# A change to a kernel

A Trainium2 kernel in Tile. Each change is traced through the code before it is run; then its result is given, and at the end why.

## The inputs

From the reference program:

~~~python
D_MODEL = 1024
BATCH = 1
SEQ = 2048
DEPTH = 1
DEC_BATCH = 8
DEC_SEQ = 4
PAST_LEN = 16384
PAGE_SIZE = 128
N_META = 16
D_MIX = D_MODEL
D_BRANCH = D_MIX // 4
SSD_HEAD_DIM = 64
SSD_HEADS = D_BRANCH // SSD_HEAD_DIM
SSD_STATE = 64
SSD_GROUPS = 2
SSD_CONV = 4
SSD_CHUNK = 128
SSD_XBC = D_BRANCH + 2 * SSD_GROUPS * SSD_STATE
S5_GROUP = 16
S5_GROUPS = D_BRANCH // S5_GROUP
S5_STATE = 64
GDN_HEAD_DIM = 64
GDN_HEADS = D_BRANCH // GDN_HEAD_DIM
GDN_CONV = 4
GDN_CHUNK = 64
GDN_QKV = 3 * D_BRANCH
HG_HEAD_DIM = 64
HG_HEADS = D_BRANCH // HG_HEAD_DIM
HG_CHUNK = 64
_IN_SIZES = (D_BRANCH, SSD_XBC, SSD_HEADS,
             D_BRANCH, D_BRANCH,
             D_BRANCH, GDN_QKV, GDN_HEADS, GDN_HEADS,
             D_BRANCH, D_BRANCH, D_BRANCH, D_BRANCH)
D_IN = 8 * D_BRANCH + SSD_XBC + GDN_QKV + SSD_HEADS + 2 * GDN_HEADS
DN_ALPHA = (2 * DEPTH) ** 0.25
DN_BETA = (8 * DEPTH) ** -0.25
LN_EPS = 1e-5
RMS_EPS = 1e-6
L2_EPS = 1e-6
_first_inputs = setup_inputs
~~~

The reference program's inputs, by name, type and shape:

~~~text
x_prompt: float32 [1, 2048, 1024]
x_sample: float32 [8, 4, 1024]
state_ssd: float32 [1, 8, 4, 64, 64]
state_ssd_conv: float32 [1, 8, 3, 512]
state_s5_re: float32 [1, 8, 16, 64]
state_s5_im: float32 [1, 8, 16, 64]
state_gdn: float32 [1, 8, 4, 64, 64]
state_gdn_conv: float32 [1, 8, 3, 768]
state_hgrn: float32 [1, 8, 4, 64, 64]
meta_tokens: float32 [16, 1024]
ln_in_g: float32 [1024]
ln_in_b: float32 [1024]
w_in: float32 [1, 1024, 3340]
ssd_conv_w: float32 [1, 4, 512]
ssd_conv_b: float32 [1, 512]
ssd_dt_bias: float32 [1, 4]
ssd_a_log: float32 [1, 4]
ssd_d: float32 [1, 4]
ssd_norm_g: float32 [1, 4, 64]
s5_lam_re: float32 [1, 16, 64]
s5_lam_im: float32 [1, 16, 64]
s5_log_dt: float32 [1, 16]
s5_b_re: float32 [1, 16, 64, 16]
s5_b_im: float32 [1, 16, 64, 16]
s5_c_re: float32 [1, 16, 16, 64]
s5_c_im: float32 [1, 16, 16, 64]
s5_d: float32 [1, 16, 16]
s5_glu_w: float32 [1, 256, 256]
s5_glu_b: float32 [1, 256]
gdn_conv_w: float32 [1, 4, 768]
gdn_conv_b: float32 [1, 768]
gdn_a_log: float32 [1, 4]
gdn_dt_bias: float32 [1, 4]
gdn_norm_g: float32 [1, 4, 64]
hg_lb_raw: float32 [1, 256]
hg_norm_g: float32 [1, 4, 64]
w_out: float32 [1, 1024, 1024]
ln_g: float32 [1, 1024]
ln_b: float32 [1, 1024]
~~~

## The kernel

This version passes the check below. Parts that the changes do not touch are left out, as marked.

~~~python
import math
from contextlib import ExitStack
import concourse.bass as bass
import concourse.tile as tile
from concourse import mybir
from concourse.masks import make_identity
import concourse._compat as _compat
def _quiet(msg, *args, **kwargs):
    kwargs.pop("level", None)
_compat.warn_once_per_call_stack = _quiet
_compat.log.warn_once_per_call_stack = _quiet
try:
# ... lines 13 to 21 left out
PSUM = bass.MemoryType.PSUM
DRAM = bass.MemoryType.DRAM
MUL, ADD, SUB = ALU.mult, ALU.add, ALU.subtract
DM = 1024
SEQ = 2048
META = 16
DB = 8
DS = 4
TP = SEQ + META
NS = DB * DS
TT = TP + NS
NT = 17
NSEG = DB + 1
LN_EPS = 1e-5
# ... lines 36 to 42 stand in the diff
    0, 256, 768, 772, 1028, 1284, 1540, 2308, 2312, 2316, 2572, 2828, 3084)
def tw(t):
    return 128 if t < 16 else 48
def dap(ap, off, dims):
    return bass.AP(tensor=ap.tensor, offset=ap.offset + off, ap=[list(d) for d in dims])
class Kern:
    def __init__(self, tc, a, o):
        self.tc, self.nc, self.a, self.o = tc, tc.nc, a, o
        nc = tc.nc
# ... lines 52 to 57 stand in the diff
    def mm(self, out, lhsT, rhs, start=True, stop=True, **kw):
        self.PE.matmul(out, lhsT, rhs, start=start, stop=stop, **kw)
    def consts(self, cp, ps):
        nc, V, S, G = self.nc, self.V, self.S, self.G
# ... lines 62 to 67 left out
        G.affine_select(out=self.triu, in_=self.ones, compare_op=ALU.is_ge, fill=0.0,
                        base=0, pattern=[[1, 128]], channel_multiplier=-1)
        self.negm = cp.tile([128, 128], F32, name="negm")
        V.tensor_scalar(self.negm, self.triu, -1.0, 1e30, op0=ADD, op1=MUL)
        self.hsel = cp.tile([128, 2], F32, name="hsel")
# ... lines 73 to 79 left out
        G.affine_select(out=e9, in_=e9, compare_op=ALU.is_ge, fill=0.0,
                        base=-12, pattern=[[1, 48]], channel_multiplier=-4)
        G.affine_select(out=e9, in_=e9, compare_op=ALU.is_ge, fill=0.0,
                        base=15, pattern=[[-1, 48]], channel_multiplier=4)
        V.memset(e9[0:1, 0:16], 1.0)
        p = ps.tile([128, 512], F32, name="px")
# ... lines 86 to 88 left out
        p = ps.tile([128, 512], F32, name="px")
# ... lines 90 to 97 left out
        a, V = self.a, self.V
# ... lines 99 to 121 left out
        p = ps.tile([128, 512], F32, name="px")
# ... lines 123 to 126 left out
        self.cw = {}
# ... lines 128 to 148 left out
        p = ps.tile([128, 512], F32, name="px")
# ... lines 150 to 160 left out
    def ln_stats(self, pool, xt, n):
        V = self.V
        st = pool.tile([128, 2, 6], F32, name="lnst")
# ... lines 164 to 169 left out
        rs = pool.tile([128, 1], F32, name="lnrs")
        self.G.tensor_tensor(rs[:n], ve[:n], self.mhalf[:n, 0:1], ALU.pow)
        return mv, rs
    def load_norm_x(self, xp, sp, t, grow, brow):
        V, G = self.V, self.G
        n = tw(t)
        xt = xp.tile([128, DM], F32, name="xt")
        for r0, k, src in self.x_rows(t):
            self.ld(xt[r0:r0 + k], src)
        mv, rs = self.ln_stats(sp, xt, n)
        V.tensor_scalar(xt[:n], xt[:n], mv[:n, 0:1], rs[:n, 0:1], op0=SUB, op1=MUL)
        G.tensor_tensor(xt[:n], xt[:n], grow[:n], MUL)
# ... lines 182 to 198 stand in the diff
            for kk in range(4):
                raw = wp.tile([128, 2, 524], F32, name="wtr", bufs=2)
                for c0, src, n in ((0, C_UB, 256), (256, C_ID, 256), (512, C_DT, 4), (516, C_A, 4), (520, C_B, 4)):
                    self.ld(raw[:, :, c0:c0 + n],
                            w_in[0, 256 * kk:256 * kk + 256, src:src + n].rearrange("(k p) c -> p k c", p=128))
                S.copy(wth[:, 2 * kk:2 * kk + 2], raw)
                V.tensor_tensor(wtl[:, 2 * kk:2 * kk + 2], raw, wth[:, 2 * kk:2 * kk + 2].bitcast(F32), SUB)
            xh, xl = self.xh, self.xl
            for t in range(NT):
                n = tw(t)
                t0 = 128 * t
                xt = self.load_norm_x(xp, sp, t, grow, brow)
                self.st(self.xn_d[t0:t0 + n], xt[:n])
                for hf in range(2):
                    p = ps.tile([128, 512], F32, name="px")
                    pv = p.rearrange("p (k c) -> p k c", k=4)
# ... lines 215 to 220 left out
                pu = pj.tile([128, 512], F32, name="pj")
                pi = pj.tile([128, 512], F32, name="pj")
# ... lines 223 to 235 left out
    def gates(self, cp, sp, ps):
        V, S = self.V, self.S
        W = 12
        def T(w=8, name=None, pool=None):
# ... lines 240 to 246 left out
        S.activation(e, ab, AF.Exp, scale=-1.0)
# ... lines 248 to 258 left out
        V.scalar_tensor_tensor(p, p, 1.0, z, op0=ADD, op1=MUL)
        V.tensor_scalar(p, p, 2.0, None, op0=MUL)
# ... lines 261 to 270 left out
        b1 = T(4, "g_b1")
# ... lines 272 to 276 left out
        pa = ps.tile([128, 512], F32, name="px")
# ... lines 278 to 303 left out
        pc = ps.tile([128, 512], F32, name="px")
# ... lines 305 to 310 left out
        for i, (t0, k) in enumerate(((0, 8), (8, 8), (16, 1))):
            pt = ps.tile([128, 512], F32, name="px")
            self.tr(pt[:16 * k, 0:128], rw[:, t0:t0 + k, :].rearrange("p t c -> p (t c)"))
            rs = sp.tile([128, 128], F32, name="g_rs", bufs=2)
            V.tensor_copy(rs[:16 * k], pt[:16 * k, 0:128])
            self.st(self.rows_d[t0:t0 + k].rearrange("t c i -> (t c) i"), rs[:16 * k])
    def proj(self, c0):
        V, S, a = self.V, self.S, self.a
        raw = self.wp.tile([128, 8, 128], F32, name="wraw", bufs=1)
        self.ld(raw, a["w_in"][0, :, c0:c0 + 128].rearrange("(k p) c -> p k c", p=128))
        wh = self.wp.tile([128, 8, 128], F32R, name="wh")
        S.copy(wh, raw)
        wl = self.wp.tile([128, 8, 128], F32R, name="wl")
        V.tensor_tensor(wl, raw, wh.bitcast(F32), SUB)
        for nb, (t0, n) in enumerate(BLK):
            p = self.pj.tile([128, 512], F32, name="pj")
            i = 0
            for k in range(8):
                for w, x in ((wh, self.xh), (wh, self.xl), (wl, self.xh)):
# ... lines 330 to 368 stand in the diff
        V.tensor_scalar(r[:48, 16], pv[:48, 16], L2_EPS, None, op0=ADD)
        rf = r.rearrange("p t h -> p (t h)")
        G.tensor_tensor(rf, rf, self.mhalf[:, 0:2 * NT], ALU.pow)
        if scale != 1.0:
# ... lines 373 to 385 stand in the diff
        n = tw(t)
        d = pool.tile([128, nh, 128], F32, name=tag)
        self.ld(d[:n, :, :n], dap(self.rows_d, (t * 16 + rows0) * 128, [[0, n], [128, nh], [1, n]]))
        m = self.negm if t < 16 else self.negm_t
        G.tensor_tensor(d[:n, :, :n], d[:n, :, :n], m[:n, None, :n].to_broadcast([n, nh, n]), ADD)
        for h in range(nh):
            S.activation(d[:n, h, :n], d[:n, h, :n], AF.Exp, bias=self.nac[:n, t, rows0 + h:rows0 + h + 1])
        return d
    def c_pre(self, p, k, q):
        V = self.V
        for t in range(NT):
            n = tw(t)
            t0 = 128 * t
            dec = self.decay(self.fp, "cdec", t, 4 + 2 * p, 2)
            pks = []
            ma = self.fp.tile([128, 2, 2, 128], F32, name="cma")
            for h in range(2):
                pk = self.pk.tile([128, 2, 256], F32, name="pk")
# ... lines 404 to 413 left out
    def base_inv(self):
        V, G = self.V, self.G
        for bt in range(3):
            nchunk = 8 if bt < 2 else 1
            npar = 16 * nchunk if bt < 2 else 8
            big = self.rp.tile([128, BIG], F32, name="raw")
            D = big[:, 0:1024].rearrange("p (j i) -> p j i", j=32)
            T = big[:, 1024:2048].rearrange("p (i c) -> p i c", i=32)
            if bt < 2:
                for c in range(8):
                    for h in range(4):
                        self.ld(D[16 * c + 4 * h:16 * c + 4 * h + 4],
                                dap(self.ma_d[8 * bt + c], h * 128, [[32 * 1024 + 32, 4], [1024, 32], [1, 32]]))
            else:
                G.memset(big[:8, 0:1024], 0.0)
                for h in range(4):
                    self.ld(D[2 * h:2 * h + 1], dap(self.ma_d[16], h * 128, [[0, 1], [1024, 32], [1, 32]]))
                    self.ld(D[2 * h + 1:2 * h + 2, 0:16, 0:16],
                            dap(self.ma_d[16], h * 128 + 32 * 1024 + 32, [[0, 1], [1024, 16], [1, 16]]))
            G.memset(big[:npar, 1024:2048], 0.0)
            G.memset(big[:npar, 1024:2048:33], 1.0)
            tmp = self.fp.tile([128, 256], F32, name="bit", bufs=1)
            for j in range(31):
                m = 31 - j
                tv = tmp[:npar, 0:m * (j + 1)].rearrange("p (i c) -> p i c", i=m)
# ... lines 439 to 445 stand in the diff
            else:
                for h in range(4):
                    for j in range(2):
                        self.st(self.tb_d[j, 16, h, 0:2], big[2 * h:2 * h + 2, 1024 * j:1024 * j + 1024])
# ... lines 450 to 456 stand in the diff
        V, S, G = self.V, self.S, self.G
        def fn(z, p):
            S.activation(z, p, AF.Silu)
            if br != "B":
                V.tensor_scalar(z, z, self.gn[br][:, j:j + 1], None, op0=MUL)
        self.stream_out(c0 + 128 * j, [(fn, self.z_d["ABCD".index(br) * 2 + j])])
# ... lines 463 to 484 stand in the diff
                self.stream_out(C_QD + 128 * j, [(lambda z, p: S.activation(z, p, AF.Silu), self.qfk_d[j])])
            for j in range(2):
# ... lines 487 to 490 left out
                def fk(z, p):
                    S.activation(z, p, AF.Sigmoid, scale=-1.0)
# ... lines 493 to 496 left out
            for j in range(2):
                self.z_tile("D", j, C_ZD)
            for g, (i0, ni, op, os_) in enumerate(((0, 4, 3, 10), (4, 6, 7, 14))):
# ... lines 500 to 506 stand in the diff
    def exp_acc(self, pool, dst, x):
        V = self.V
        sh = list(dst.shape)
# ... lines 510 to 515 left out
        V.tensor_scalar(n, n, MAGIC, None, op0=ADD)
# ... lines 517 to 519 left out
        V.tensor_scalar(dst, r, 1.0 / 5040.0, None, op0=MUL)
        for k in (720.0, 120.0, 24.0, 6.0, 2.0, 1.0):
            V.scalar_tensor_tensor(dst, dst, 1.0 / k, r, op0=ADD, op1=MUL)
        V.tensor_scalar(dst, dst, 1.0, None, op0=ADD)
        V.tensor_scalar(n, n, 127.0, 8388608.0, op0=ADD, op1=MUL)
        V.tensor_copy(i, n)
        V.tensor_tensor(dst, dst, i.bitcast(F32), MUL)
    def b_setup(self, bp, tp, ps):
        V, S, G, a = self.V, self.S, self.G, self.a
        TWO_PI = 2.0 * math.pi
        def P(name):
            return bp.tile([128, 16], F32, name=name)
# ... lines 532 to 535 left out
        p = ps.tile([128, 512], F32, name="pb")
# ... lines 537 to 551 left out
        V.tensor_scalar(k, k, MAGIC, None, op0=ADD)
        V.tensor_scalar(k, k, -MAGIC, None, op0=ADD)
        r = P("br")
        c1 = 6.28125
        c2 = 0.0019350051879882812
# ... lines 557 to 563 left out
        V.tensor_scalar(m, r2, math.pi, None, op0=ALU.is_gt)
# ... lines 565 to 602 left out
        b1 = tp.tile([128, 16, 16], F32, name="bs_b1")
        b2 = tp.tile([128, 16, 16], F32, name="bs_b2")
# ... lines 605 to 621 left out
        for dst, n1, n2 in ((Xc, "s5_c_re", "s5_c_im"), (Yc, "s5_c_im", "s5_c_re")):
# ... lines 623 to 625 left out
            p = ps.tile([128, 512], F32, name="pb")
# ... lines 627 to 632 left out
        tw9 = tp.tile([128, 16, 9, 16], F32, name="bs_w9")
# ... lines 634 to 640 left out
        self.W1 = bp.tile([128, 16, 128], F32, name="W1")
        for gq in range(4):
            wt = tp.tile([128, 4, 8, 16], F32, name="bs_wt")
            wu = tp.tile([128, 4, 8, 16], F32, name="bs_wu")
            for g in range(4):
                gg = 4 * gq + g
                s8 = [128, 8, 16]
                V.tensor_tensor(wt[:, g], X[:, gg:gg + 1, :].to_broadcast(s8), self.rev(pr, gg).to_broadcast(s8), MUL)
                V.tensor_tensor(wu[:, g], Y[:, gg:gg + 1, :].to_broadcast(s8), self.rev(pi, gg).to_broadcast(s8), MUL)
            V.tensor_tensor(wt, wt, wu, ADD)
            p = ps.tile([128, 512], F32, name="pb")
# ... lines 652 to 659 stand in the diff
        for gq in range(4):
            p = ps.tile([128, 512], F32, name="pb")
# ... lines 662 to 672 stand in the diff
        vr, vi = P("bvr"), P("bvi")
        for _ in range(3):
# ... lines 675 to 677 left out
        self.cosT = bp.tile([128, 16, 65], F32, name="cosT")
        self.sinT = bp.tile([128, 16, 65], F32, name="sinT")
# ... lines 680 to 703 left out
        for dst, src in ((self.l8i, pi[:, 8]), (self.l4i, pi[:, 4])):
            V.tensor_copy(dst, src)
            V.tensor_scalar(dst[0:64], dst[0:64], -1.0, None, op0=MUL)
        self.H0 = bp.tile([128, 16], F32, name="bH0")
        V.memset(self.H0, 0.0)
        self.gw = bp.tile([128, 2, 256], F32, name="gluw")
# ... lines 710 to 712 left out
    def swap(self, dst, src):
        self.st(dst[0:64], src[64:128])
# ... lines 715 to 757 stand in the diff
                gp = 4 * hq + g
                for k in range(2):
                    for gh in range(2):
                        gg = 8 * gh + gp
                        o = p[64 * gh:64 * gh + 64, 128 * g:128 * g + 128]
                        if k == 0:
                            self.mm(o, U[:, gp, gh, :], self.Tz[:, gg], start=True, stop=False)
                        else:
                            self.mm(o, H[:, gg, 0:64], self.Pw[:, gg, 1:9].rearrange("p d q -> p (d q)"),
# ... lines 767 to 773 stand in the diff
                self.tr(p[:, 128 * i:128 * i + 128], Yg[:, 4 * iq + i].rearrange("p g q -> p (g q)"))
            pv = p.rearrange("p (i h c) -> p i h c", i=4, h=2)
            for gh in range(2):
                V.tensor_copy(y5[:, gh, :, 4 * iq:4 * iq + 4].rearrange("p c i -> p i c"), pv[:, :, gh, :])
# ... lines 778 to 784 stand in the diff
            for k in range(2):
                self.mm(p[:, 0:n], self.gw[:, k, 128 * e:128 * e + 128], y5[:, k, 0:n], start=(k == 0), stop=(k == 1))
            sg = tp.tile([128, 512], F32, name="b_sg")
# ... lines 788 to 802 stand in the diff
            self.tr(p[:, 18 * g:18 * g + 18], ug[:, g].rearrange("p j q -> p (j q)"))
        U = tp.tile([128, 16, 18], F32, name="b_Ut")
        S.copy(U, p[:, 0:288].rearrange("p (g c) -> p g c", g=16))
        p = ps.tile([128, 512], F32, name="pb")
        for g in range(16):
            self.mm(p[:, 18 * g:18 * g + 18], self.W1[:, g, :], U[:, g, :])
        Vt = tp.tile([128, 16, 18], F32, name="b_Vt")
        S.copy(Vt, p[:, 0:288].rearrange("p (g c) -> p g c", g=16))
# ... lines 811 to 813 left out
        p = ps.tile([128, 512], F32, name="pb")
# ... lines 815 to 820 left out
        def step(dst, src, w, lr, li, v):
            sh = [128, w, 16]
            self.swap(hs[:, 0:w], src)
            V.tensor_tensor(dst, src, lr[:, None, :].to_broadcast(sh), MUL)
            V.tensor_tensor(tm[:, 0:w], hs[:, 0:w], li[:, None, :].to_broadcast(sh), MUL)
            V.tensor_tensor(dst, dst, tm[:, 0:w], ADD)
            V.tensor_tensor(dst, dst, v.rearrange("p g c -> p c g"), ADD)
        step(H[:, 1:2], H[:, 0:1], 1, self.l8r, self.l8i, Vt[:, :, 0:1])
        step(H[:, 10:11], H[:, 1:2], 1, self.l8r, self.l8i, Vt[:, :, 1:2])
        fs = tp.tile([128, 8, 16], F32, name="b_fs")
        step(fs, H[:, 2:10], 8, self.l4r, self.l4i, Vt[:, :, 10:18])
        p = ps.tile([128, 512], F32, name="pb")
# ... lines 833 to 835 left out
        V.tensor_copy(so[:16, 0], p[:16, 0:128])
        V.tensor_copy(so[:, 1], p[:, 128:256])
# ... lines 838 to 844 stand in the diff
                gg = 4 * gq + g
                o = p[:10, 128 * g:128 * g + 128]
                self.mm(o, U[:, gg, 0:10], self.Tz[:, gg], start=True, stop=False)
                self.mm(o, H[:, 0:10, gg], self.Pw[:, gg, 1:9].rearrange("p d q -> p (d q)"), start=False, stop=True)
            S.activation(Yg[:, :, 4 * gq:4 * gq + 4, :].rearrange("p i g q -> p g i q"),
                         p[:10].rearrange("p (g i q) -> p g i q", g=4, i=8), AF.Gelu_apprx_tanh)
        y5 = tp.tile([128, 2, 48], F32, name="b_y5t")
        p = ps.tile([128, 512], F32, name="pb")
        for i in range(8):
            for gh in range(2):
                q = 10 * (2 * i + gh)
                self.tr(p[:, q:q + 10], Yg[:, i, 8 * gh:8 * gh + 8, :].rearrange("p g q -> p (g q)"))
        pv = p[:, 0:160].rearrange("p (i h c) -> p i h c", i=8, h=2)
# ... lines 858 to 861 left out
    def ep_load(self, t):
        n = tw(t)
        ep = self.tp.tile([128, 4, 128], F32, name="ep")
        for h in range(2):
            self.ld(ep[64 * h:64 * h + 64, :, :n],
                    dap(self.rows_d, (t * 16 + 8 + h) * 128, [[0, 64], [256, 4], [1, n]]))
        return ep
    def a_chunk(self, t, ep, y6):
        V, S, G = self.V, self.S, self.G
        tp, n, t0 = self.tp, tw(t), 128 * t
# ... lines 872 to 874 left out
        L = self.decay(tp, "a_L", t, 0, 4)
        p = self.pa.tile([128, 512], F32, name="pa")
# ... lines 877 to 883 left out
        bt = tp.tile([128, 128], F32, name="a_bt")
        S.copy(bt[:n], p[:n, 256:384])
        scs = [self.pa.tile([128, 512], F32, name="pa") for _ in range(2)]
# ... lines 887 to 891 left out
        p = self.pa.tile([128, 512], F32, name="pa")
# ... lines 893 to 911 left out
            p = self.pa.tile([128, 512], F32, name="pa")
# ... lines 913 to 932 left out
                p = self.pa.tile([128, 512], F32, name="pa")
# ... lines 934 to 940 left out
    def c_chunk(self, t, ep, y6):
        V, S, G = self.V, self.S, self.G
        tp, n, t0 = self.tp, tw(t), 128 * t
# ... lines 944 to 957 left out
        if not tail:
# ... lines 959 to 962 left out
            v1 = [self.pc.tile([128, 4, 32], F32, name="pc") for _ in range(2)]
            v1s = tp.tile([128, 4, 32], F32, name="c_v1")
            for h in range(4):
                for b in range(2):
                    lo, hi = slice(64 * b, 64 * b + 32), slice(64 * b + 32, 64 * b + 64)
                    self.mm(v1[b][hi, h], MT[lo, h, hi], Tc[lo, h], tile_position=(64 * b, 64 * b + 32))
            for b in range(2):
                hi = slice(64 * b + 32, 64 * b + 64)
                S.copy(v1s[hi], v1[b][hi])
            x1 = [self.pc.tile([128, 4, 32], F32, name="pc") for _ in range(2)]
            for h in range(4):
                for b in range(2):
                    lo, hi = slice(64 * b, 64 * b + 32), slice(64 * b + 32, 64 * b + 64)
                    self.mm(x1[b][lo, h], v1s[hi, h], N[hi, h, hi], tile_position=(64 * b + 32, 64 * b))
            for b in range(2):
                lo, hi = slice(64 * b, 64 * b + 32), slice(64 * b + 32, 64 * b + 64)
                S.copy(N[lo, :, hi], x1[b][lo])
            p = self.pc.tile([128, 512], F32, name="pc")
# ... lines 981 to 985 left out
            p = self.pc.tile([128, 512], F32, name="pc")
# ... lines 987 to 991 left out
            p = self.pc.tile([128, 512], F32, name="pc")
# ... lines 993 to 1000 left out
        p = self.pc.tile([128, 512], F32, name="pc")
# ... lines 1002 to 1008 left out
        p = self.pc.tile([128, 512], F32, name="pc")
        rp = p[:, 0:256].rearrange("p (g d) -> p g d", g=2)
# ... lines 1011 to 1023 left out
        p = self.pc.tile([128, 512], F32, name="pc")
# ... lines 1025 to 1029 left out
        p = self.pc.tile([128, 512], F32, name="pc")
# ... lines 1031 to 1042 left out
            p2 = self.pc.tile([128, 512], F32, name="pc")
# ... lines 1044 to 1051 left out
            p = self.pc.tile([128, 512], F32, name="pc")
# ... lines 1053 to 1064 left out
    def tail_state(self, S9, kd, vflat, pool, tag, cdf):
        V, tp = self.V, self.tp
# ... lines 1067 to 1071 left out
        for g in range(2):
            for s3 in range(3):
# ... lines 1074 to 1079 left out
                pv = p[:, 0:384].rearrange("p (s d) -> p s d", s=3)
# ... lines 1081 to 1084 left out
    def d_group(self, t0c, nch, y6s):
        V, S, G = self.V, self.S, self.G
        tp = self.tp
# ... lines 1088 to 1090 left out
        t0 = 128 * t0c
# ... lines 1092 to 1105 left out
        p = self.pd.tile([128, 512], F32, name="pd")
        pv = p[:, 0:4 * nch].rearrange("p (c h) -> p c h", h=4)
# ... lines 1108 to 1120 left out
        while s < lim:
# ... lines 1122 to 1125 left out
            p = self.pd.tile([128, 512], F32, name="pd")
# ... lines 1127 to 1132 left out
            pa = p[:, 0:4 * nch * w].rearrange("p (a b r) -> p a b r", a=4 * nch, b=nb)
# ... lines 1134 to 1161 left out
            p = self.pd.tile([128, 512], F32, name="pd")
# ... lines 1163 to 1166 left out
            p = self.pd.tile([128, 512], F32, name="pd")
# ... lines 1168 to 1177 left out
                p = self.pd.tile([128, 512], F32, name="pd")
# ... lines 1179 to 1191 left out
                p2 = self.pd.tile([128, 512], F32, name="pd")
# ... lines 1193 to 1204 left out
    def final(self, t, y6):
        V, S, G, tp = self.V, self.S, self.G, self.tp
        n, t0 = tw(t), 128 * t
        sq = tp.tile([128, 6, 128], F32, name="f_sq")
        S.activation(sq[:, :, :n], y6[:, :, :n], AF.Square)
        p = self.pa.tile([128, 512], F32, name="pa")
        for i in range(6):
            self.mm(p[:n, 2 * i:2 * i + 2], sq[:, i, :n], self.hsel)
        r = tp.tile([128, 12], F32, name="f_r")
        if n < 128:
            V.memset(r, 1.0)
        V.tensor_scalar(r[:n], p[:n, 0:12], 1.0 / 64.0, RMS_EPS, op0=MUL, op1=ADD)
        G.tensor_tensor(r, r, self.mhalf[:, 0:12], ALU.pow)
        p = self.pa.tile([128, 512], F32, name="pa")
        self.tr(p[:12, 0:128], r)
        rs = tp.tile([12, 128], F32, name="f_rs")
        V.tensor_copy(rs, p[:12, 0:128])
        self.st(self.r_d[t], rs)
        R = tp.tile([128, 6, 128], F32, name="f_R")
        for h in range(2):
            self.ld(R[64 * h:64 * h + 64, :, :n], dap(self.r_d, t * 12 * 128 + h * 128, [[0, 64], [256, 6], [1, n]]))
        z = tp.tile([128, 6, 128], F32, name="f_z")
# ... lines 1227 to 1237 stand in the diff
        for half in range(2):
            h = op.tile([128, 8, 512], F32R, name=f"woh{half}")
            l = op.tile([128, 8, 512], F32R, name=f"wol{half}")
            for kk in range(4):
                raw = op.tile([128, 2, 512], F32, name="wor", bufs=1)
                self.ld(raw, a["w_out"][0, 256 * kk:256 * kk + 256, 512 * half:512 * half + 512]
                        .rearrange("(k p) c -> p k c", p=128))
                self.S.copy(h[:, 2 * kk:2 * kk + 2], raw)
                self.V.tensor_tensor(l[:, 2 * kk:2 * kk + 2], raw, h[:, 2 * kk:2 * kk + 2].bitcast(F32), SUB)
# ... lines 1247 to 1255 stand in the diff
        V.tensor_tensor(ml[:, :, :n], mx[:, :, :n], mh[:, :, :n].bitcast(F32), SUB)
        xt = self.xop.tile([128, DM], F32, name="xt")
        self.ld(xt[:n], self.xn_d[128 * t:128 * t + n])
        for half in range(2):
            wh, wl = self.wo[half]
            p = po.tile([128, 512], F32, name="po")
            i = 0
            for k in range(8):
                for l, w in ((mh, wh), (mh, wl), (ml, wh)):
                    self.mm(p[:n], l[:, k, :n], w[:, k, :], start=(i == 0), stop=(i == 23))
                    i += 1
            c = slice(512 * half, 512 * half + 512)
            V.scalar_tensor_tensor(xt[:n, c], xt[:n, c], ALPHA, p[:n], op0=MUL, op1=ADD)
        mv, rs = self.ln_stats(self.xop, xt, n)
        V.tensor_scalar(xt[:n], xt[:n], mv[:n, 0:1], rs[:n, 0:1], op0=SUB, op1=MUL)
        G.tensor_tensor(xt[:n], xt[:n], self.go[:n], MUL)
        G.tensor_tensor(xt[:n], xt[:n], self.bo[:n], ADD)
        yp, ys = self.o[0][0], self.o[1].rearrange("b s d -> (b s) d")
        if t == 0:
            self.st(yp[0:112], xt[16:128])
        elif t < 16:
            self.st(yp[128 * t - 16:128 * t + 112], xt)
        else:
            self.st(yp[2032:2048], xt[0:16])
            self.st(ys, xt[16:48])
    def chunk_setup(self, sp):
        V, G, a = self.V, self.G, self.a
# ... lines 1283 to 1304 left out
        V, G, a = self.V, self.G, self.a
# ... lines 1306 to 1327 left out
    def tail_store(self, br):
        o = self.o
        for g in range(2):
            for h in range(2):
# ... lines 1332 to 1336 left out
                self.st(o[op][0, 0, hd], src[:, 0])
                self.st(dap(o[os_], hd * 4096, [[64, 64], [16384, 8], [1, 64]]), src[:, 1:9])
    def run(self):
        tc, nc = self.tc, self.nc
        with ExitStack() as ctx:
            dr = ctx.enter_context(tc.tile_pool(name="dram", bufs=1, space=DRAM))
            cp = ctx.enter_context(tc.tile_pool(name="cp", bufs=1))
            self.u_d = dr.tile([TT, 256], F32, name="u_d")
            self.xn_d = dr.tile([TT, DM], F32, name="xn_d")
            self.v_d = dr.tile([TT, 256], F32, name="v_d")
            self.rows_d = dr.tile([NT, 16, 128], F32, name="rows_d")
            self.nrm_d = [dr.tile([NT, 2, 128], F32, name=f"nrm{i}") for i in range(4)]
            self.qkv_d = dr.tile([6, 128, TT], F32, name="qkv_d")
# ... lines 1350 to 1356 stand in the diff
            self.gat = cp.tile([128, NT, 12], F32, name="gat")
# ... lines 1358 to 1408 stand in the diff
                    self.tail_load(br)
                    if br == "C":
                        self.c_chunk(16, ep, y6)
                    elif br == "A":
                        self.a_chunk(16, ep, y6)
# ... lines 1414 to 1421 stand in the diff
        "s5_b_im", "s5_c_re", "s5_c_im", "s5_d", "s5_glu_w", "s5_glu_b", "gdn_conv_w", "gdn_conv_b", "gdn_a_log",
        "gdn_dt_bias", "gdn_norm_g", "hg_lb_raw", "hg_norm_g", "w_out", "ln_g", "ln_b"]
_OUTS = [((1, 2048, 1024), "float32"), ((8, 4, 1024), "float32"),
# ... lines 1425 to 1449 left out
~~~

## The check

Each version is built for the chip and then run in the instruction-level simulator with its race detector on. The run must end, and the outputs must be finite and agree with the reference within bounds. A version can fail by a data race, a semaphore race, a deadlock, NaN or inf, wrong values, a read of memory that it has not written, or a refusal by the build. The simulator fills memory that was never written with NaN and refuses most reads of bytes that still belong to an earlier tile. Tile gives a tile its slot at its first write; tiles of one tag take their slots in the order in which the code first writes them, while other ready work may be reordered; a deadlock over slots is found when the kernel is built.

## Change 1, to the kernel above

~~~diff
--- before.py
+++ after.py
@@ -36,7 +36,7 @@
 RMS_EPS = 1e-6
 L2_EPS = 1e-6
 ALPHA = 2.0 ** 0.25
-BLK = [(0, 420), (420, 420), (840, 420), (1260, 420), (1680, 416)]
+BLK = [(0, 512), (512, 512), (1024, 384), (1408, 384), (1792, 304)]
 RAWW = 3 + TP + 7 * DB
 BIG = 2176
 C_ZA, C_XBC, C_DT, C_ZB, C_UB, C_ZC, C_QKV, C_B, C_A, C_ZD, C_QD, C_FD, C_ID = (
@@ -52,6 +52,8 @@
         self.V, self.S, self.G, self.PE = nc.vector, nc.scalar, nc.gpsimd, nc.tensor
         self.ld = nc.sync.dma_start
         self.st = nc.sync.dma_start
+    def pool(self, name, bufs, **kw):
+        return self.tc.tile_pool(name=name, bufs=bufs, reuse_waits="tile", **kw)
     def tr(self, out, in_):
         n = in_.shape[0]
         self.PE.transpose(out, in_, self.ident[:n, :n])
@@ -182,17 +184,17 @@
         G.tensor_tensor(xt[:n], xt[:n], brow[:n], ADD)
         return xt
     def bcast_row(self, pool, src, name):
-        t = pool.tile([128, DM], F32, name=name)
+        t = pool.tile([128, DM], F32, name=name, bufs=1)
         self.ld(t, dap(src, 0, [[0, 128], [1, DM]]))
         return t
     def phase1a(self, sp, ps, pj):
         nc, V, S, G, a = self.nc, self.V, self.S, self.G, self.a
         with ExitStack() as ctx:
             tc = self.tc
-            wp = ctx.enter_context(tc.tile_pool(name="wt", bufs=1))
-            xp = ctx.enter_context(tc.tile_pool(name="xp", bufs=3))
-            grow = self.bcast_row(wp, a["ln_in_g"], "grow")
-            brow = self.bcast_row(wp, a["ln_in_b"], "brow")
+            xp = ctx.enter_context(self.pool("xp", 3))
+            grow = self.bcast_row(xp, a["ln_in_g"], "grow")
+            brow = self.bcast_row(xp, a["ln_in_b"], "brow")
+            wp = ctx.enter_context(self.pool("wt", 1))
             w_in = a["w_in"]
             wth = wp.tile([128, 8, 524], F32R, name="wth")
             wtl = wp.tile([128, 8, 524], F32R, name="wtl")
@@ -330,39 +332,43 @@
                     self.mm(p[:, 0:n], w[:, k, :], x[:, k, t0:t0 + n], start=(i == 0), stop=(i == 23))
                     i += 1
             yield nb, t0, n, p
-    def conv_tile(self, i, c0):
-        V, S = self.V, self.S
+    def conv_tile(self, i, c0, nrm=None):
+        V, S, G = self.V, self.S, self.G
         raw = self.rp.tile([128, BIG], F32, name="raw")
         V.memset(raw[:, 0:3], 0.0)
         sv = raw[:, 3 + TP:RAWW].rearrange("p (b k) -> p b k", k=7)
         V.tensor_copy(sv[:, :, 0:3], self.hist[:, i].rearrange("p (b k) -> p b k", k=3))
+        acc = self.rp.tile([128, RAWW], F32, name="acc")
+        w, b = self.cw[i]
+        if nrm is not None:
+            pv = self.ps.tile([128, 512], F32, name="px")[:, 0:2 * NT].rearrange("p (t h) -> p t h", h=2)
         for nb, t0, n, p in self.proj(c0):
             m = min(n, TP - t0)
             S.copy(raw[:, 3 + t0:3 + t0 + m], p[:, 0:m])
+            hi = t0 + n
             if m < n:
                 S.copy(sv[:, :, 3:7], p[:, m:n].rearrange("p (b k) -> p b k", k=4))
-        V.tensor_copy(self.cst[:, i, 0:3], raw[:, TP:TP + 3])
-        V.tensor_copy(self.cst[:, i, 3:27].rearrange("p (b k) -> p b k", k=3), sv[:, :, 4:7])
-        w, b = self.cw[i]
-        acc = self.rp.tile([128, RAWW], F32, name="acc")
-        L = RAWW - 3
-        S.activation(acc[:, 0:L], raw[:, 3:3 + L], AF.Identity, bias=b, scale=w[3])
-        for k in range(3):
-            V.scalar_tensor_tensor(acc[:, 0:L], raw[:, k:k + L], w[k], acc[:, 0:L], op0=MUL, op1=ADD)
-        tmp = self.fp.tile([128, NS], F32, name="cvt")
-        av = acc[:, TP + 3:TP + 3 + 7 * DB].rearrange("p (b k) -> p b k", k=7)
-        S.activation(tmp.rearrange("p (b k) -> p b k", k=4), av[:, :, 0:4], AF.Silu)
-        S.activation(acc[:, 0:TP], acc[:, 0:TP], AF.Silu)
-        V.tensor_copy(acc[:, TP:TT], tmp)
-        return raw, acc
-    def l2n(self, raw, acc, dst, scale, nd):
-        V, S, G = self.V, self.S, self.G
-        S.activation(raw[:, 0:TT], acc[:, 0:TT], AF.Square)
-        p = self.ps.tile([128, 512], F32, name="px")
-        pv = p[:, 0:2 * NT].rearrange("p (t h) -> p t h", h=2)
-        for t in range(NT):
-            n = tw(t)
-            self.mm(pv[:n, t], raw[:, 128 * t:128 * t + n], self.hsel)
+                hi = RAWW - 3
+            G.tensor_scalar(acc[:, t0:hi], raw[:, 3 + t0:3 + hi], w[3], b, op0=MUL, op1=ADD)
+            for k in range(3):
+                V.scalar_tensor_tensor(acc[:, t0:hi], raw[:, k + t0:k + hi], w[k], acc[:, t0:hi], op0=MUL, op1=ADD)
+            S.activation(acc[:, t0:t0 + m], acc[:, t0:t0 + m], AF.Silu)
+            if m < n:
+                V.tensor_copy(self.cst[:, i, 0:3], raw[:, TP:TP + 3])
+                V.tensor_copy(self.cst[:, i, 3:27].rearrange("p (b k) -> p b k", k=3), sv[:, :, 4:7])
+                tmp = self.fp.tile([128, NS], F32, name="cvt")
+                av = acc[:, TP + 3:TP + 3 + 7 * DB].rearrange("p (b k) -> p b k", k=7)
+                S.activation(tmp.rearrange("p (b k) -> p b k", k=4), av[:, :, 0:4], AF.Silu)
+                V.tensor_copy(acc[:, TP:TT], tmp)
+            if nrm is not None:
+                G.tensor_tensor(raw[:, t0:t0 + n], acc[:, t0:t0 + n], acc[:, t0:t0 + n], MUL)
+                for t in range(t0 // 128, (t0 + n + 127) // 128):
+                    self.mm(pv[:tw(t), t], raw[:, 128 * t:128 * t + tw(t)], self.hsel)
+        if nrm is not None:
+            self.l2n(raw, acc, pv, *nrm)
+        return acc
+    def l2n(self, raw, acc, pv, dst, scale, nd):
+        V, G = self.V, self.G
         r = self.fp.tile([128, NT, 2], F32, name="l2r")
         V.memset(r[:, 16], 1.0)
         V.tensor_scalar(r[:, 0:16], pv[:, 0:16], L2_EPS, None, op0=ADD)
@@ -373,13 +379,14 @@
             V.tensor_scalar(rf, rf, scale, None, op0=MUL)
         pt = self.ps.tile([128, 512], F32, name="px")
         self.tr(pt[:2 * NT, 0:128], rf)
-        rs = self.fp.tile([2 * NT, 128], F32, name="l2s")
+        rs = self.fp.tile([2 * NT, 128], F32, name="l2s", bufs=1)
         V.tensor_copy(rs, pt[:2 * NT, 0:128])
         self.st(nd.rearrange("t h i -> (t h) i"), rs)
         for h in range(2):
             self.ld(raw[64 * h:64 * h + 64, 0:128 * NT],
                     dap(nd, h * 128, [[0, 64], [256, NT], [1, 128]]))
-        V.tensor_tensor(acc[:, 0:TT], acc[:, 0:TT], raw[:, 0:TT], MUL)
+        for t0, n in BLK:
+            V.tensor_tensor(acc[:, t0:t0 + n], acc[:, t0:t0 + n], raw[:, t0:t0 + n], MUL)
         self.st(dst, acc[:, 0:TT])
     def decay(self, pool, tag, t, rows0, nh):
         S, G = self.S, self.G
@@ -439,7 +446,7 @@
                 G.tensor_tensor(tv, D[:npar, j, j + 1:32, None].to_broadcast([npar, m, j + 1]),
                                 T[:npar, j:j + 1, 0:j + 1].to_broadcast([npar, m, j + 1]), MUL)
                 G.tensor_tensor(T[:npar, j + 1:32, 0:j + 1], T[:npar, j + 1:32, 0:j + 1], tv, ADD)
-            V.tensor_copy(D[:npar], T[:npar].rearrange("p i c -> p c i"))
+            G.tensor_copy(D[:npar], T[:npar].rearrange("p i c -> p c i"))
             if bt < 2:
                 for j, src in ((0, big[:, 0:1024]), (1, big[:, 1024:2048])):
                     self.st(self.tb_d[j, 8 * bt:8 * bt + 8].rearrange("t h b e -> (t h b) e"), src)
@@ -450,7 +457,7 @@
     def stream_out(self, c0, outs):
         for nb, t0, n, p in self.proj(c0):
             for fn, dst in outs:
-                z = self.fp.tile([128, 420], F32, name="zs")
+                z = self.fp.tile([128, 512], F32, name="zs")
                 fn(z[:, 0:n], p[:, 0:n])
                 self.st(dst[:, t0:t0 + n], z[:, 0:n])
     def z_tile(self, br, j, c0):
@@ -463,22 +470,20 @@
     def phase1b(self, sp):
         tc, V, S, G, a = self.tc, self.V, self.S, self.G, self.a
         with ExitStack() as ctx:
-            self.wp = ctx.enter_context(tc.tile_pool(name="wp", bufs=2))
-            self.rp = ctx.enter_context(tc.tile_pool(name="rp", bufs=2))
-            self.fp = ctx.enter_context(tc.tile_pool(name="fp", bufs=2))
+            self.wp = ctx.enter_context(self.pool("wp", 2))
+            self.rp = ctx.enter_context(self.pool("rp", 2))
+            self.fp = ctx.enter_context(self.pool("fp", 2))
             for p in range(2):
-                rk, k = self.conv_tile(4 + 2 + p, C_QKV + 256 + 128 * p)
-                rq, q = self.conv_tile(4 + p, C_QKV + 128 * p)
-                self.l2n(rk, k, self.qkv_d[2 + p], 1.0, self.nrm_d[2 * p])
-                self.l2n(rq, q, self.qkv_d[p], 0.125, self.nrm_d[2 * p + 1])
+                k = self.conv_tile(6 + p, C_QKV + 256 + 128 * p, (self.qkv_d[2 + p], 1.0, self.nrm_d[2 * p]))
+                q = self.conv_tile(4 + p, C_QKV + 128 * p, (self.qkv_d[p], 0.125, self.nrm_d[2 * p + 1]))
                 self.z_tile("C", p, C_ZC)
                 self.z_tile("B", p, C_ZB)
                 self.c_pre(p, k, q)
             for j in range(2):
-                _, v = self.conv_tile(4 + 4 + j, C_QKV + 512 + 128 * j)
+                v = self.conv_tile(8 + j, C_QKV + 512 + 128 * j)
                 self.st(self.qkv_d[4 + j], v[:, 0:TT])
             for j in range(4):
-                _, v = self.conv_tile(j, C_XBC + 128 * j)
+                v = self.conv_tile(j, C_XBC + 128 * j)
                 self.st(self.xbc_d[j], v[:, 0:TT])
             self.base_inv()
             for j in range(2):
@@ -500,7 +505,7 @@
                 for i in range(ni):
                     p = self.ps.tile([128, 512], F32, name="px")
                     self.tr(p[:27, 0:128], self.cst[:, i0 + i])
-                    s = self.fp.tile([27, 128], F32, name="cso")
+                    s = self.fp.tile([128, 512], F32, name="zs")[:27, 0:128]
                     V.tensor_copy(s, p[:27, 0:128])
                     self.st(self.o[op][0, 0, :, 128 * i:128 * i + 128], s[0:3])
                     self.st(self.o[os_][0].rearrange("b k c -> (b k) c")[:, 128 * i:128 * i + 128], s[3:27])
@@ -652,8 +657,7 @@
             for g in range(4):
                 self.tr(p[:, 128 * g:128 * g + 128], wt[:, g].rearrange("p j q -> p (j q)"))
             S.copy(self.W1[:, 4 * gq:4 * gq + 4], p.rearrange("p (g n) -> p g n", g=4))
-        kp = tp.tile([16, 16, 256], F32, name="bs_kp")
-        G.memset(kp[:, :, 0:128], 0.0)
+        kp = tp.tile([16, 16, 128], F32, name="bs_w9")
         dd = tp.tile([16, 16, 16], F32, name="bs_dd")
         self.ld(dd, dap(a["s5_d"], 0, [[0, 16], [16, 16], [1, 16]]))
         V.tensor_tensor(dd, dd, self.ident[:16, None, :16].to_broadcast([16, 16, 16]), MUL)
@@ -662,11 +666,12 @@
             for g in range(4):
                 gg = 4 * gq + g
                 self.mm(p[:16, 128 * g:128 * g + 128], X[:, gg, :], self.Pw[:, gg, 0:8].rearrange("p d q -> p (d q)"))
-            S.copy(kp[:, 4 * gq:4 * gq + 4, 128:256], p[:16].rearrange("p (g n) -> p g n", g=4))
-        V.tensor_tensor(kp[:, :, 128:144], kp[:, :, 128:144], dd, ADD)
+            S.copy(kp[:, 4 * gq:4 * gq + 4], p[:16].rearrange("p (g n) -> p g n", g=4))
+        V.tensor_tensor(kp[:, :, 0:16], kp[:, :, 0:16], dd, ADD)
         self.Tz = bp.tile([128, 16, 128], F32, name="Tz")
+        G.memset(self.Tz, 0.0)
         for j in range(8):
-            self.st(self.Tz[16 * j:16 * j + 16], kp[:, :, 128 - 16 * j:256 - 16 * j])
+            self.st(self.Tz[16 * j:16 * j + 16, :, 16 * j:128], kp[:, :, 0:128 - 16 * j])
         ur, ui = P("bur"), P("bui")
         V.tensor_copy(ur, cs)
         V.tensor_copy(ui, sn)
@@ -715,43 +720,43 @@
         self.st(dst[64:128], src[0:64])
     def b_main(self, blk, bp, tp, ps):
         V, S, G = self.V, self.S, self.G
-        ut = tp.tile([128, 8, 128], F32, name="b_ut")
+        ut = tp.tile([128, 8, 128], F32, name="b1")
         for gh in range(2):
             self.ld(ut[64 * gh:64 * gh + 64],
                     dap(self.u_d, 512 * blk * 256 + 128 * gh, [[8 * 256, 64], [256, 8], [1, 128]]))
-        ug = tp.tile([128, 8, 8, 16], F32, name="b_ug")
+        ug = tp.tile([128, 8, 8, 16], F32, name="b2")
         V.tensor_copy(ug.rearrange("p g j q -> p j g q"), ut.rearrange("p j (g q) -> p j g q", q=16))
-        U = tp.tile([128, 8, 2, 64], F32, name="b_U")
+        U = tp.tile([128, 8, 2, 64], F32, name="b3")
         for hq in range(2):
             p = ps.tile([128, 512], F32, name="pb")
             for g in range(4):
                 gp = 4 * hq + g
                 self.tr(p[:, 128 * g:128 * g + 128], ug[:, gp].rearrange("p j q -> p (j q)"))
             S.copy(U[:, 4 * hq:4 * hq + 4], p.rearrange("p (g h c) -> p g h c", g=4, h=2))
-        Vt = tp.tile([128, 16, 64], F32, name="b_V")
+        Vt = tp.tile([128, 16, 64], F32, name="b4")
         for gh in range(2):
             p = ps.tile([128, 512], F32, name="pb")
             for gp in range(8):
                 self.mm(p[:, 64 * gp:64 * gp + 64], self.W1[:, 8 * gh + gp, :], U[:, gp, gh, :])
             S.copy(Vt[:, 8 * gh:8 * gh + 8], p.rearrange("p (g c) -> p g c", g=8))
-        Vs = tp.tile([128, 16, 64], F32, name="b_Vs")
+        Vs = tp.tile([128, 16, 64], F32, name="b5")
         self.swap(Vs, Vt)
-        d1 = tp.tile([128, 16, 65], F32, name="b_d1")
+        d1 = tp.tile([128, 16, 65], F32, name="b6")
         V.tensor_copy(d1[:, :, 0:1], self.H0[:, :, None])
         V.tensor_tensor(d1[:, :, 1:65], Vt, self.cosT[:, :, 1:65], MUL)
         G.tensor_tensor(Vs, Vs, self.sinT[:, :, 1:65], MUL)
         V.tensor_tensor(d1[:, :, 1:65], d1[:, :, 1:65], Vs, ADD)
-        Gt = tp.tile([128, 16, 65], F32, name="b_G")
+        Gt = tp.tile([128, 16, 65], F32, name="b4")
         V.tensor_tensor_scan(Gt.rearrange("p g c -> p (g c)"), self.rdec.rearrange("p g c -> p (g c)"),
                              d1.rearrange("p g c -> p (g c)"), 0.0, MUL, ADD)
-        Gs = tp.tile([128, 16, 65], F32, name="b_Gs")
+        Gs = tp.tile([128, 16, 65], F32, name="b5")
         self.swap(Gs, Gt)
         H = d1
         V.tensor_tensor(H, Gt, self.cosT, MUL)
         G.tensor_tensor(Gs, Gs, self.sinT, MUL)
         V.tensor_tensor(H, H, Gs, SUB)
         V.tensor_copy(self.H0[:, :, None], H[:, :, 64:65])
-        Yg = tp.tile([128, 8, 8, 16], F32, name="b_Yg")
+        Yg = tp.tile([128, 8, 8, 16], F32, name="b1")
         for hq in range(2):
             p = ps.tile([128, 512], F32, name="pb")
             for g in range(4):
@@ -767,7 +772,7 @@
                                     start=False, stop=True)
             S.activation(Yg[:, :, 4 * hq:4 * hq + 4, :].rearrange("p i g q -> p g i q"),
                          p.rearrange("p (g i q) -> p g i q", g=4, i=8), AF.Gelu_apprx_tanh)
-        y5 = tp.tile([128, 2, 64, 8], F32, name="b_y5")
+        y5 = tp.tile([128, 2, 64, 8], F32, name="b2")
         for iq in range(2):
             p = ps.tile([128, 512], F32, name="pb")
             for i in range(4):
@@ -778,7 +783,7 @@
         self.b_glu(tp, ps, y5.rearrange("p h c i -> p h (c i)"), 512 * blk, 512)
     def b_glu(self, tp, ps, y5, t0, n):
         V, S = self.V, self.S
-        z = tp.tile([128, 2, 512], F32, name="b_z")
+        z = tp.tile([128, 2, 512], F32, name="b4")
         self.ld(z[:, :, 0:n], self.z_d[2:4, :, t0:t0 + n].rearrange("j p t -> p j t"))
         for e in range(2):
             p = ps.tile([128, 512], F32, name="pb")
@@ -788,15 +793,15 @@
             S.activation(sg[:, 0:n], p[:, 0:n], AF.Sigmoid, bias=self.glub[:, e:e + 1])
             V.tensor_tensor(z[:, e, 0:n], z[:, e, 0:n], sg[:, 0:n], MUL)
             V.tensor_tensor(z[:, e, 0:n], z[:, e, 0:n], y5[:, e, 0:n], MUL)
-        self.st(self.yb_d[:, :, t0:t0 + n].rearrange("j p t -> p j t"), z[:, :, 0:n])
+        self.st(self.mix_d[2:4, :, t0:t0 + n].rearrange("j p t -> p j t"), z[:, :, 0:n])
     def b_tail(self, bp, tp, ps):
         V, S, G, a = self.V, self.S, self.G, self.a
-        ut = tp.tile([18, 8, 256], F32, name="b_Vs")
+        ut = tp.tile([18, 8, 256], F32, name="b1")
         V.memset(ut, 0.0)
         self.ld(ut[0:2], dap(self.u_d, 2048 * 256, [[8 * 256, 2], [256, 8], [1, 256]]))
         for j in range(2):
             self.ld(ut[2 + 8 * j:10 + 8 * j, 4 * j:4 * j + 4], dap(self.u_d, TP * 256, [[4 * 256, 8], [256, 4], [1, 256]]))
-        ug = tp.tile([18, 16, 8, 16], F32, name="b_Gs")
+        ug = tp.tile([18, 16, 8, 16], F32, name="b2")
         V.tensor_copy(ug.rearrange("p g j q -> p j g q"), ut.rearrange("p j (g q) -> p j g q", q=16))
         p = ps.tile([128, 512], F32, name="pb")
         for g in range(16):
@@ -838,7 +843,7 @@
         for j in range(2):
             self.st(self.o[4 + j][0, 0], so[:16, 0, 64 * j:64 * j + 64])
             self.st(self.o[11 + j][0].rearrange("b g n -> (b g) n"), so[:, 1, 64 * j:64 * j + 64])
-        Yg = tp.tile([10, 8, 16, 16], F32, name="b_Yg")
+        Yg = tp.tile([10, 8, 16, 16], F32, name="b1")
         for gq in range(4):
             p = ps.tile([128, 512], F32, name="pb")
             for g in range(4):
@@ -1227,11 +1232,9 @@
         self.ld(z[:, 0:2, :n], self.z_d[0:2, :, t0:t0 + n].rearrange("j p t -> p j t"))
         self.ld(z[:, 2:6, :n], self.z_d[4:8, :, t0:t0 + n].rearrange("j p t -> p j t"))
         V.tensor_tensor(y6[:, :, :n], y6[:, :, :n], R[:, :, :n], MUL)
-        mx = self.mxp.tile([128, 8, 128], F32, name="mx")
-        self.ld(mx[:, 2:4, :n], self.yb_d[:, :, t0:t0 + n].rearrange("j p t -> p j t"))
-        V.tensor_tensor(mx[:, 0:2, :n], y6[:, 0:2, :n], z[:, 0:2, :n], MUL)
-        V.tensor_tensor(mx[:, 4:8, :n], y6[:, 2:6, :n], z[:, 2:6, :n], MUL)
-        return mx
+        V.tensor_tensor(y6[:, :, :n], y6[:, :, :n], z[:, :, :n], MUL)
+        self.st(self.mix_d[0:2, :, t0:t0 + n].rearrange("j p t -> p j t"), y6[:, 0:2, :n])
+        self.st(self.mix_d[4:8, :, t0:t0 + n].rearrange("j p t -> p j t"), y6[:, 2:6, :n])
     def out_setup(self, op):
         a = self.a
         self.wo = {}
@@ -1247,9 +1250,11 @@
             self.wo[half] = (h, l)
         self.go = self.bcast_row(op, a["ln_g"], "o_go")
         self.bo = self.bcast_row(op, a["ln_b"], "o_bo")
-    def out_chunk(self, t, mx, op, po):
+    def out_chunk(self, t, op, po):
         V, S, G = self.V, self.S, self.G
         n = tw(t)
+        mx = op.tile([128, 8, 128], F32, name="o_mx", bufs=2)
+        self.ld(mx[:, :, :n], self.mix_d[:, :, 128 * t:128 * t + n].rearrange("j p t -> p j t"))
         mh = op.tile([128, 8, 128], F32R, name="o_mh", bufs=1)
         ml = op.tile([128, 8, 128], F32R, name="o_ml", bufs=1)
         S.copy(mh[:, :, :n], mx[:, :, :n])
@@ -1350,7 +1355,7 @@
             self.xbc_d = dr.tile([4, 128, TT], F32, name="xbc_d")
             self.qfk_d = dr.tile([6, 128, TT], F32, name="qfk_d")
             self.z_d = dr.tile([8, 128, TT], F32, name="z_d")
-            self.yb_d = dr.tile([2, 128, TT], F32, name="yb_d")
+            self.mix_d = dr.tile([8, 128, TT], F32, name="mix_d")
             self.ma_d = [dr.tile([128, 2, 4, 128], F32, name=f"ma{t}") for t in range(NT)]
             self.tb_d = dr.tile([2, NT, 4, 4, 1024], F32, name="tb_d")
             self.r_d = dr.tile([NT, 12, 128], F32, name="r_d")
@@ -1358,51 +1363,48 @@
             self.V.memset(self.gat[:, 16], 0.0)
             self.cst = cp.tile([128, 10, 27], F32, name="cst")
             with ExitStack() as c1:
-                xk = c1.enter_context(tc.tile_pool(name="xk", bufs=1))
-                self.ps = c1.enter_context(tc.tile_pool(name="ps", bufs=2, space=PSUM))
-                self.pj = c1.enter_context(tc.tile_pool(name="pj", bufs=4, space=PSUM))
-                self.pk = c1.enter_context(tc.tile_pool(name="pk", bufs=2, space=PSUM))
+                xk = c1.enter_context(self.pool("xk", 1, side="right"))
+                self.ps = c1.enter_context(self.pool("ps", 2, space=PSUM))
+                self.pj = c1.enter_context(self.pool("pj", 4, space=PSUM))
+                self.pk = c1.enter_context(self.pool("pk", 2, space=PSUM))
                 self.xh = xk.tile([128, 8, TT], F32R, name="xh")
                 self.xl = xk.tile([128, 8, TT], F32R, name="xl")
                 self.consts(cp, self.ps)
-                with tc.tile_pool(name="sp0", bufs=1) as sp:
+                with self.pool("sp0", 1) as sp:
                     self.small_loads(cp, sp, self.ps)
-                with tc.tile_pool(name="sp1", bufs=3) as sp:
+                with self.pool("sp1", 3) as sp:
                     self.phase1a(sp, self.ps, self.pj)
-                with tc.tile_pool(name="sp2", bufs=1) as sp:
+                with self.pool("sp2", 1) as sp:
                     self.gates(cp, sp, self.ps)
                 self.phase1b(None)
-            with ExitStack() as cb:
-                bp = cb.enter_context(tc.tile_pool(name="bp", bufs=1))
-                bt = cb.enter_context(tc.tile_pool(name="btp", bufs=1))
-                pb = cb.enter_context(tc.tile_pool(name="pb", bufs=4, space=PSUM))
-                self.b_setup(bp, bt, pb)
-                for blk in range(4):
-                    self.b_main(blk, bp, bt, pb)
-                self.b_tail(bp, bt, pb)
             with ExitStack() as c2:
-                st = c2.enter_context(tc.tile_pool(name="st", bufs=1))
-                self.tp = c2.enter_context(tc.tile_pool(name="tp", bufs=1))
-                self.mxp = c2.enter_context(tc.tile_pool(name="mxp", bufs=1))
-                self.pa = c2.enter_context(tc.tile_pool(name="pa", bufs=2, space=PSUM))
-                self.pc = c2.enter_context(tc.tile_pool(name="pc", bufs=2, space=PSUM))
-                self.pd = c2.enter_context(tc.tile_pool(name="pd", bufs=2, space=PSUM))
+                st = c2.enter_context(self.pool("st", 1))
+                self.tp = c2.enter_context(self.pool("tp", 1))
+                self.pa = c2.enter_context(self.pool("pa", 2, space=PSUM))
+                self.pc = c2.enter_context(self.pool("pc", 2, space=PSUM))
+                self.pd = c2.enter_context(self.pool("pd", 2, space=PSUM))
+                self.st9 = st
                 self.chunk_setup(st)
-                op = c2.enter_context(tc.tile_pool(name="op", bufs=1))
-                self.xop = c2.enter_context(tc.tile_pool(name="xop", bufs=2))
-                po = c2.enter_context(tc.tile_pool(name="po", bufs=2, space=PSUM))
+                with ExitStack() as cb:
+                    bp = cb.enter_context(self.pool("bp", 1, side="right"))
+                    pb = cb.enter_context(self.pool("pb", 2, space=PSUM))
+                    with self.pool("bs", 1, side="right") as bs:
+                        self.b_setup(bp, bs, pb)
+                    bt = cb.enter_context(self.pool("bt", 1, side="right"))
+                    for g in range(4):
+                        self.chunk_group(2 * g)
+                        self.b_main(g, bp, bt, pb)
+                    self.b_tail(bp, bt, pb)
+                op = c2.enter_context(self.pool("op", 1, side="right"))
+                self.xop = c2.enter_context(self.pool("xop", 2, side="right"))
+                po = c2.enter_context(self.pool("po", 2, space=PSUM))
                 self.out_setup(op)
-                for t0 in range(0, 16, 2):
-                    y6 = [self.tp.tile([128, 6, 128], F32, name="y6", bufs=4) for _ in range(2)]
-                    for c in range(2):
-                        ep = self.ep_load(t0 + c)
-                        self.c_chunk(t0 + c, ep, y6[c])
-                        self.a_chunk(t0 + c, ep, y6[c])
-                    self.d_group(t0, 2, y6)
-                    for c in range(2):
-                        mx = self.final(t0 + c, y6[c])
-                        self.out_chunk(t0 + c, mx, op, po)
-                self.st9 = st
+                for g in range(4, 8):
+                    self.chunk_group(2 * g)
+                    for t in range(3 * (g - 4), 3 * (g - 4) + 3):
+                        self.out_chunk(t, op, po)
+                for t in range(12, 16):
+                    self.out_chunk(t, op, po)
                 y6 = self.tp.tile([128, 6, 128], F32, name="y6", bufs=4)
                 ep = self.ep_load(16)
                 for br in "CAD":
@@ -1414,8 +1416,17 @@
                     else:
                         self.d_group(16, 1, [y6])
                     self.tail_store(br)
-                mx = self.final(16, y6)
-                self.out_chunk(16, mx, op, po)
+                self.final(16, y6)
+                self.out_chunk(16, op, po)
+    def chunk_group(self, t0):
+        y6 = [self.tp.tile([128, 6, 128], F32, name="y6", bufs=4) for _ in range(2)]
+        for c in range(2):
+            ep = self.ep_load(t0 + c)
+            self.c_chunk(t0 + c, ep, y6[c])
+            self.a_chunk(t0 + c, ep, y6[c])
+        self.d_group(t0, 2, y6)
+        for c in range(2):
+            self.final(t0 + c, y6[c])
 _INS = ["x_prompt", "x_sample", "state_ssd", "state_ssd_conv", "state_s5_re", "state_s5_im", "state_gdn",
         "state_gdn_conv", "state_hgrn", "meta_tokens", "ln_in_g", "ln_in_b", "w_in", "ssd_conv_w", "ssd_conv_b",
         "ssd_dt_bias", "ssd_a_log", "ssd_d", "ssd_norm_g", "s5_lam_re", "s5_lam_im", "s5_log_dt", "s5_b_re",
~~~

### Trace

1. The hunks, in diff order.
   - `BLK`: 512, 512, 384, 384, 304 columns.
   - `pool` helper adding `reuse_waits="tile"`. `bcast_row` takes `bufs=1`. `grow`/`brow` move to `xp`, opened before `wt`.
   - `conv_tile`: convolution, Silu and squares per block on `raw` and `acc`; `px` bank `pv` is filled inside. `l2n` receives `pv`; `l2s` has one buffer.
   - `base_inv`: last copy goes to GpSimd. `zs` is 512 wide. `cso` becomes a slice of `zs`.
   - `kp` shrinks to [16,16,128] under tag `bs_w9`; `Tz` is zeroed, then partly stored.
   - `b_main`, `b_glu`, `b_tail`: tags `b1` to `b6`.
   - `mix_d` replaces `yb_d` and `mx`; `final` stores, `out_chunk` loads `o_mx`.
   - `run`: pool sides, B interleaved with the first four chunk groups, output lagging behind.

2. `BLK`: starts 0, 512, 1024, 1408, 1792; the end is 2096 = `TT`. A 512-column fp32 output is 2048 bytes, one bank, which is the Trainium skill's limit per matmul (PSUM page). The `zs` width matches. In the last block `m = min(304, 2064-1792) = 272`, leaving 32 = 8·4 columns for `sv[:, :, 3:7]`.

3. Does a block's convolution read `raw` not yet written? Block 0 copies into `raw[3:515]`; the taps read `raw[k:k+512]`, up to 513, and `raw[3:515]` for w[3]. Columns 0 to 2 come from the memset. Block 1024 reads `raw[1024:1411]`, whose first three columns are the preceding copy's tail. In the last block `hi = 2120`, and the reads end at `raw[2122]`. `RAWW` is 2123; the seven-wide rows are filled by `hist` in 0:3 and by the copy in 3:7. All are written.

4. Do the squares destroy history for the next block? `raw[:, t0:t0+n]` is overwritten; for block 0 that is 0 to 511. Block 512 starts its tap reads at 512, 513, 514, which still hold values copied as `raw[3:515]`. The middle block 1024 overwrites 1024 to 1407, and the next begins at 1408. In the last block, `cst` reads `raw[TP:TP+3]` and `sv[:, :, 4:7]` in earlier code lines than the square over 1792 to 2095. Tile records that as write after read.

5. Sample columns: `av` views `acc[2067:2123]`, with the last used column at 2067+49+3 = 2119, inside `acc[1792:2120]`. Silu goes to `tmp`, and `tmp` then fills `acc[2064:2096]`. Main Silu covers 1792 to 2063, so nothing is applied twice. Sample b has its outputs at 2067+7b+j, which matches the raw offset of three.

6. Norm matmuls: the ranges of `t` are 0–3, 4–7, 8–10, 11–13, 14–16; for the last, (2096+127)//128 = 17. Each column pair is written once; at t=16 48 rows are written, while `l2n` reads `pv[:48, 16]` and presets `r[:, 16]` to 1.0. Every `start=True` clears bits over the bank, but no group stays open across another, so sums remain intact.

7. Slots in `px`: `pv_k`, `pt_k`, then `pv_q`, `pt_q` with two buffers. `pv_k` is finished by the two reads in `l2n`, so `pv_q` needs nothing later than itself. `raw` and `acc` each hold two, for k and q. The next pair waits for `c_pre` to finish, and `c_pre` does not wait on the next pair. No cycle appears.

8. `G.tensor_scalar(acc, raw, w[3], b)`: SBUF operands with per-partition scalars that the old activation took as scale and bias. GpSimd touches no PSUM here; `raw` was copied from PSUM by ScalarE. The square and `G.tensor_copy(D, T...)` are also SBUF only. The Pool copy works within partitions, and the GPSIMD warning concerns other cores' partitions; Tile supplies the waits anyway.

9. `Tz`: previously block row j held columns `128-16j` to `256-16j` of the padded `kp`, namely 16j zeros and then the first 128-16j taps. Now the memset gives the zeros and `Tz[16j:16j+16, :, 16j:128]` receives `kp[:, :, 0:128-16j]`. For j=0 that is 128 columns, for j=4 64, for j=7 16. `dd` is added at 0:16, the old 128:144. Overlapping writes follow the memset by tracking. The tag `bs_w9` holds 9216 bytes for `tw9` and 8192 for `kp`; the uses of `tw9` lie in omitted lines, and no printed line after `kp` reads it.

10. B tags, could a tile wait on its successor? `b1`: `ut` is last read by the `ug` copy, then `Yg`. `b2`: `ug` ends at the transposes, then `y5`. `b4`: `Vt` ends at the swap and `cosT` product, before the scan writes `Gt`; `Gt` ends at its swap and the H product, before `z` is loaded. `b5`: `Vs` is consumed into `d1` before `Gs`. In the tail, `ut` [18,8,256] ends before `Yg`. Every predecessor finishes without its successor.

11. PSUM pools: phase 1 has 2+4+2 = 8 banks. Later `pa`, `pc`, `pd` take 6 and `pb` 2; `po` takes 2 after `pb` closes. Printed `pb` uses hold one tile at a time, so halving it from four makes no cycle.

12. `mix_d`: who writes before `out_chunk` loads all eight rows? `b_glu` writes rows 2–3 for all 2048 columns over four blocks, and the tail call, partly omitted, formerly wrote `yb_d` through the same line. `final` writes 0–1 and 4–7. Output begins after groups 0–4, so chunks 0–9 exist when t=0..2 load. Group 6 has chunks through 13 when t=6..8 load; group 7 has all when 9..11 load. t=16 follows `final(16, y6)`. The row order A, B, C, D agrees with the former `mx`. These are tracked DRAM tiles, so store and load are ordered.

13. `final` multiplies `y6` by `R`, then by `z` ordered `z_d[0:2]`, `z_d[4:8]`, the same pairs as before. The stores read `y6`, and its four slots are reclaimed only afterwards.

14. Space: phase 1b's `fp` changes by +704 for `zs`, -512 for `l2s`, -1024 for `cso`, a fall. In the last phase `o_mx` adds 8192 while `mxp` drops 4096; the total is unprintable because of omitted tiles. B buffers overlap the chunk pools, but `op` and `xop`, whose printed tiles exceed 90 KB, are not open then. `st9` is set before any tail use. The right-side pools close in stack order.

15. The riskiest access is the square over `raw` between blocks; it is closed by `raw[:, k + t0:k + hi]` starting exactly where the overwritten range ends. Remaining doubt lies in the untotalled SBUF space and the pool options. No printed line leads to a failure, so the forecast is that it passes.

Verdict before the run: it passes the check (chance of passing: 83 in 100).

### Result

The version passed the check.

## Why change 1 passed

A near version deadlocked:

~~~text
DeadlockException: Deadlock detected!
Tile xt_10246 (needed by I-10247, InstDMACopy from kernel.py::1263) is waiting for a slot of tag 'xt' (without tag= or offset=, a tile's tag is its name) of pool 'xop' (bufs=2); all of that tag's slots are held by xt_10100, xt_10173.
Tile b5_9403 (needed by I-9404, InstTensorCopy from kernel.py::805) is waiting for a slot of tag 'b5' (without tag= or offset=, a tile's tag is its name) of pool 'bt' (bufs=1); all of that tag's slots are held by b5_9398.
If the tiles on a line above must be live at the same time, raise bufs= for their tag or give some of them another tag.
  line 1457, in kernel: with _tile.TileContext(nc) as tc:
~~~

From that version to this one:

~~~diff
--- before.py
+++ after.py
@@ -797,10 +797,10 @@
     def b_tail(self, bp, tp, ps):
         V, S, G, a = self.V, self.S, self.G, self.a
-        ut = tp.tile([18, 8, 256], F32, name="b5")
+        ut = tp.tile([18, 8, 256], F32, name="b1")
         V.memset(ut, 0.0)
         self.ld(ut[0:2], dap(self.u_d, 2048 * 256, [[8 * 256, 2], [256, 8], [1, 256]]))
         for j in range(2):
             self.ld(ut[2 + 8 * j:10 + 8 * j, 4 * j:4 * j + 4], dap(self.u_d, TP * 256, [[4 * 256, 8], [256, 4], [1, 256]]))
-        ug = tp.tile([18, 16, 8, 16], F32, name="b5")
+        ug = tp.tile([18, 16, 8, 16], F32, name="b2")
         V.tensor_copy(ug.rearrange("p g j q -> p j g q"), ut.rearrange("p j (g q) -> p j g q", q=16))
         p = ps.tile([128, 512], F32, name="pb")
~~~

The place that could most easily have broken is the shared, single-buffer tags of pool `bt`, above all in `b_tail`, where `ut` and `ug` must be live together: `V.tensor_copy(ug.rearrange("p g j q -> p j g q"), ut.rearrange("p j (g q) -> p j g q", q=16))` reads one while writing the other. A tile takes its slot at its first write, and `ug`'s first write is that copy. This version names them `"b1"` and `"b2"`, so each has its own slot. `ut` is last read by the copy and `Yg` of the tail takes `b1` later; `ug` ends at the transposes.

In the near version both are `"b5"` with one buffer. The message says `b5_9403`, needed by an InstTensorCopy, waits while `b5_9398` holds the slot: the copy needs the slot that is freed only after the copy has read `ut`. That is a cycle of the copy with itself, found at build. The `xop` line names `xt_10246` waiting behind `xt_10100` and `xt_10173`; likely this is downstream, since every `out_chunk` comes after `b_tail` in the code and its pools `op`, `xop` and `po` are opened only where those of B have closed, and `xt` itself has two buffers as in this version.

On a chip. No chip run of this version is shown, and a pass in the simulator leaves that open.

The trace in hindsight. The forecast was right. Step 10 decided it: it lists `ut` under `b1` and `ug` under `b2` in the order of `b_main`, and closes `b1`, `b2`, `b4` and `b5` by last reads. For the tail it states that `ut` ends before `Yg`, but does not name `ug` there or say outright that `ut` and `ug` are live together, which is the point that the near version broke.

Step 11 says "Printed `pb` uses hold one tile at a time"; this fits the printed lines, but others are omitted. Steps 9 and 12 rested in part on omitted lines (uses of `tw9`, the tail's call to `b_glu`); the pass settles those for the check. Step 15's doubts, SBUF space and the pool options, are settled too.

To carry over. When tiles are moved onto shared tags with one buffer, check each instruction that reads one tile and makes the first write of another: if both carry the same tag, that instruction waits for a slot that only its own completion frees.
